# A change to a kernel

A Trainium2 kernel in raw Bass for eight cores. Each change is traced through the code before it is run; then its result is given, and at the end why.

## The inputs

From the reference program:

~~~python
D_MODEL = 1024
BATCH = 1
SEQ = 1024
DEPTH = 1
CHUNK = 64
N_META = 16
N_HEADS = 8
HEAD_DIM = 64
V_HEAD_DIM = 2 * HEAD_DIM
QK_COLS = N_HEADS * 2 * HEAD_DIM
ATTN_WIDTH = N_HEADS * V_HEAD_DIM
ROPE_DIMS = HEAD_DIM // 4
ROPE_THETA = 500000.0
Q_BLOCK = 128
NEG_INF = -1e30
CONV_WIDTH = D_MODEL
CONV_K = 31
SPLIT_IDX = [QK_COLS, 2 * QK_COLS, 2 * QK_COLS + ATTN_WIDTH,
             2 * QK_COLS + ATTN_WIDTH + 2 * CONV_WIDTH]
IN_COLS = 2 * QK_COLS + ATTN_WIDTH + 2 * CONV_WIDTH + 2 * D_MODEL
PEER_HEADS = 8
PEER_KEYS = 128
PEER_N = PEER_KEYS * PEER_KEYS
PEER_DKEY = 256
PEER_TOPK = 16
PEER_TOKEN_BLOCK = 128
LN_EPS = 1e-5
DEEPNORM_ALPHA = (2 * DEPTH) ** 0.25
DEEPNORM_BETA = (8 * DEPTH) ** -0.25
kernel_name = "hybrid_diffattn_conformer_peer_block"
~~~

The reference program's inputs, by name, type and shape, before any split over the cores:

~~~text
x: float32 [1, 1024, 1024]
meta: float32 [16, 1024]
ln_in_g: float32 [1024]
ln_in_b: float32 [1024]
w_in: float32 [1, 1024, 7168]
b_in: float32 [1, 7168]
lambda_q1: float32 [1, 64]
lambda_k1: float32 [1, 64]
lambda_q2: float32 [1, 64]
lambda_k2: float32 [1, 64]
subln_g: float32 [1, 128]
w_attn_proj: float32 [1, 1024, 1024]
dw_kernel: float32 [1, 31, 1024]
dw_bias: float32 [1, 1024]
conv_ln_g: float32 [1, 1024]
conv_ln_b: float32 [1, 1024]
w_conv_proj: float32 [1, 1024, 1024]
b_conv_proj: float32 [1, 1024]
w_out: float32 [1, 1024, 1024]
b_out: float32 [1, 1024]
ln1_g: float32 [1, 1024]
ln1_b: float32 [1, 1024]
peer_wq: float32 [1, 1024, 2048]
peer_subkeys: float32 [1, 8, 2, 128, 128]
peer_u: float32 [1, 16384, 1024]
peer_v: float32 [1, 16384, 1024]
ln2_g: float32 [1, 1024]
ln2_b: float32 [1, 1024]
~~~

## The kernel

This version passes the check below. Parts that the changes do not touch are left out, as marked.

~~~python
import math
import concourse.bass as bass
from concourse import mybir
F32 = mybir.dt.float32
F32R = mybir.dt.float32r
U32 = mybir.dt.uint32
ACT = mybir.ActivationFunctionType
ALU = mybir.AluOpType
AX = mybir.AxisListType
CORES = 8
P = 128
D = 1024
# ... lines 13 to 23 left out
KEYS = 128
# ... lines 25 to 34 left out
MASKED = -1e30
OWN = PAD
META = PAD + T
COLS = PAD + L
C_QKV = 0
C_GLU = C_QKV + 12
C_QKV2 = C_GLU + 16
C_FILL = C_QKV2 + 12
FILL_GROUPS = [("gate", 0), ("gate", 1), ("conv", 0), ("gate", 2), ("conv", 1), ("gate", 3)]
C_ATTN = C_FILL + 4 * len(FILL_GROUPS)
C_OUT = C_ATTN + 8
C_QUERY = C_OUT + 8
C_U = C_QUERY + 16
C_V = C_U + 128
# ... lines 49 to 61 stand in the diff
         (0, 1, 2, 3, 10, 11, 12, 13, 14, 15, 18, 19, 20, 21),
         (0, 1, 2, 3, 10, 11, 12, 13, 14), (0, 1, 2, 3, 10, 11, 12, 13, 14, 16, 17)]
HIGHS = [(4, 5, 6, 7, 8, 9)] * 3 + [(4, 5, 6, 7, 8)] * 2
ROPE_SLOTS = (13, 14, 15)
LENT = {13: C_FILL - 1, 14: C_FILL - 1, 15: C_FILL - 1, 16: C_V - 1, 17: C_V - 1, 18: C_FILL + 16, 19: C_FILL + 16, 20: C_FILL + 16, 21: C_FILL + 16}
SLOTS = 22
# ... lines 68 to 74 stand in the diff
            r = min(SPOTS[use], key=lambda x: last.get(x, -1))
# ... lines 76 to 81 stand in the diff
            if i not in WHOLE:
                last[h] = i
            loads[r] = loads.get(r, 0) + 1
            self.landed.append(16 * loads[r])
class Chain:
    def __init__(self, eng, sem):
        self.eng, self.sem, self.n = eng, sem, 0
    def mark(self, ins):
        ins.then_inc(self.sem, 1)
        self.n += 1
        return self.n
    def then(self, ins):
        self.eng.wait_ge(self.sem, self.mark(ins))
def row(ap, n=P):
# ... lines 96 to 100 left out
def encoder_block(nc, A, out):
    def sem(name):
        return nc.alloc_semaphore(name=name)
# ... lines 104 to 106 left out
    KB = 1024
    identity = place("identity", [P, P], 0)
    X = 512 + 64 * KB
    TAIL = X + 128 * KB
# ... lines 111 to 128 left out
    raw_slot = [place(f"raw{j}", [P, D], x) for j, x in enumerate(slot_at)]
    part_slot = [place(f"part{j}", [P, D], x, F32R) for j, x in enumerate(slot_at)]
    ring = Ring()
# ... lines 132 to 180 left out
    hot1 = place("hot1", [P, 2, BATCH, KEYS], slot_at[9])
    hot2 = place("hot2", [P, 2, BATCH, KEYS], slot_at[15])
    c_hi = place("c_hi", [P, 2, 4, P], slot_at[9], F32R)
    c_lo = place("c_lo", [P, 2, 4, P], slot_at[15], F32R)
    picks = place("picks", [P, 3, P], TAIL + 12 * KB)
# ... lines 186 to 225 left out
    at = TAIL + 13 * KB + 512
    chan = small("chan", [P, 5, KD])
    lam = small("lam", [P, 6])
    sub_g = small("sub_g", [P, 2])
    stats = small("stats", [P, 2, 6])
    mv = small("mv", [P, 2, 2])
    std = small("std", [P, 2, 2])
    negmax = small("negmax", [P, 2])
    sums = small("sums", [P, 2, 2])
    rr = small("rr", [P, 2, 2])
    o_ms = small("o_ms", [P, 5, HEADS])
    iota = small("iota", [P, KEYS])
    eps = small("eps", [P, 1])
    ln_sum = small("ln_sum", [P, 2, 3])
# ... lines 240 to 246 stand in the diff
    x_in = [sem("x_in0"), sem("x_in1")]
    x_used, ln_var, ln_std, ln_xn = sem("x_used"), sem("ln_var"), sem("ln_std"), sem("ln_xn")
    ln_tr, ln_hi, ln_lo = sem("ln_tr"), sem("ln_hi"), sem("ln_lo")
    chain, act_chain, eps_set = sem("chain"), sem("act_chain"), sem("eps_set")
    halved, mask_made, lam_sum, lam_exp = sem("halved"), sem("mask_made"), sem("lam_sum"), sem("lam_exp")
    glu_copied, glu_sum, glu_ev, u_done, u_masked = sem("glu_copied"), sem("glu_sum"), sem("glu_ev"), sem("u_done"), sem("u_masked")
    tap_done, conv_done = sem("tap_done"), sem("conv_done")
    pj, q_ev, q_rope, q_tr, q_turned, v_ev, v_meta = (sem(x) for x in ("pj", "q_ev", "q_rope", "q_tr", "q_turned",
                                                                      "v_ev", "v_meta"))
    tab_cols, tab_tr, tab_made = sem("tab_cols"), sem("tab_tr"), sem("tab_made")
    kj, k_ev, k_clear, k_rope = sem("kj"), sem("k_ev"), sem("k_clear"), sem("k_rope")
    swap_in = [sem("swap_in0"), sem("swap_in1")]
    kb_in = sem("kb_in")
    at_s, at_mx, at_ex, at_rr, at_mix = (sem("at_" + x) for x in ("s", "mx", "ex", "rr", "mix"))
    at_rest = sem("at_rest")
    at_tr, at_wt, at_o, at_oev = (sem("at_" + x) for x in ("tr", "wt", "o", "oev"))
    y_tr, y_ev, y_var, y_std, y_hat = (sem("y_" + x) for x in ("tr", "ev", "var", "std", "hat"))
    z_tr, z_s, z_hi, z_lo = (sem("z_" + x) for x in ("tr", "s", "hi", "lo"))
    tgb_in, cdb_in, ga_ev, ga_th = (sem(x) for x in ("tgb_in", "cdb_in", "ga_ev", "ga_th"))
    o_small, o_var, o_std, o_norm = (sem("o_" + x) for x in ("small", "var", "std", "norm"))
    o_biased = sem("o_biased")
    o_tr, o_hi, o_lo = (sem("o_" + x) for x in ("tr", "hi", "lo"))
    m_done, m_tr, m_hi, m_lo, m_late = (sem("m_" + x) for x in ("done", "tr", "hi", "lo", "late"))
    o_late = sem("o_late")
    ln1_in, r_var, r_std, h1_done = (sem(x) for x in ("ln1_in", "r_var", "r_std", "h1_done"))
    h_tr, h_hi, h_lo, h_all = (sem("h_" + x) for x in ("tr", "hi", "lo", "all"))
    sub_in = sem("sub_in")
    qy_ev, qy_tr, qy_tev, qy_s, qy_sev = (sem("qy_" + x) for x in ("ev", "tr", "tev", "s", "sev"))
    cv_found, cv_exp, picked, p_tr, p_ev = (sem(x) for x in ("cv_found", "cv_exp", "picked", "p_tr", "p_ev"))
    ge, g_mm, g_ev = (sem(x) for x in ("ge", "g_mm", "g_ev"))
    hot_dve, hot_act, hot_bare = (sem(x) for x in ("hot_dve", "hot_act", "hot_bare"))
    vt, cf_done, ch, cl = sem("vt"), sem("cf_done"), sem("ch"), sem("cl")
    ln2_in, f_first, f_var, f_std = (sem(x) for x in ("ln2_in", "f_first", "f_var", "f_std"))
    f_done, f_out = sem("f_done"), sem("f_out")
    ATTN_ORDER = (2, 3, 0, 1, 6, 7, 4, 5)
    OUT_ORDER = (0, 1, 4, 5, 2, 3, 6, 7)
    QKV_ORDER = (0, 1, 2, 3, 8, 9, 10, 11, 4, 5, 6, 7)
    def chunk_source(i):
        for first in (C_QKV, C_QKV2):
            if first <= i < first + 12:
                return A["weights"][first + QKV_ORDER[i - first]]
        if C_ATTN <= i < C_OUT:
            return A["weights"][C_ATTN + ATTN_ORDER[i - C_ATTN]]
        if C_OUT <= i < C_QUERY:
            return A["weights"][C_OUT + OUT_ORDER[i - C_OUT]]
        if i < C_U:
            return A["weights"][i]
        return A["u"][i - C_U] if i < C_V else A["v"][i - C_V]
    def hi(i):
        return part_slot[ring.hi[i]][:, :]
    def lo(i):
        return part_slot[ring.lo[i]][:, :]
    def raw(i):
        return raw_slot[ring.raw[i]][:, :]
# ... lines 301 to 306 left out
    AHEAD = (2, 2)
    FILL = 7
    def fill_bank(g):
        return FILL if g < len(FILL_GROUPS) - 1 else 4
    def glu_bank(x):
        return W_AT[0][0] if x % 4 == 1 else FILL
    def half_tiles(bank, f, n=P):
        return PS[:, bank, :].rearrange("p (k c) -> p k c", k=4)[:, :, 0:n]
    LN_ROWS = [P] * 8 + [PAD + M]
    def ln_cols(j):
        if j < TILES - 1:
            return [(0, P, OWN + j * P)]
        return [(0, PAD, 0), (PAD, M, META)]
    def meta_part(j, c0):
        return j == TILES - 1 and c0 == META
    def ln_bank(f):
        return 6 + f
    def scaled_by_act(b):
        return b % 3 != 2
    def batch_count(b):
        return len([x for x in range(b + 1) if scaled_by_act(x) == scaled_by_act(b)])
    def fused(x):
        return x >= 2 and x % 8 in (0, 3, 6)
    def taps_until(step):
        return 3 + 5 * step
    tap_products_made = [x for x in range(2, 2 * TAPS) if not fused(x)]
    def prod_of(x):
        return prod[tap_products_made.index(x) % len(prod)]
    def qkv_first(half):
        return C_QKV2 if half else C_QKV
    def qkv_done(eng, half, u):
        first = qkv_first(half)
        if u == 0:
            eng.wait_ge(used, first + 4)
        elif u == TILES:
            eng.wait_ge(used, first + 8)
        else:
            eng.wait_ge(pj, half * (TILES - 1) + u)
    def key_done(eng, half, h):
        if h == HALF - 1:
            eng.wait_ge(used, qkv_first(half) + 12)
# ... lines 348 to 355 left out
    with nc.Block() as block:
        @block.sync
        def _(sp):
# ... lines 359 to 362 left out
            in_rope = min(i for i in range(CHUNKS) if ring.raw[i] in ROPE_SLOTS)
            in_values = min(i for i in range(CHUNKS) if ring.raw[i] >= 18)
            for i in range(CHUNKS):
# ... lines 366 to 370 left out
                if ring.raw_before[i] is not None:
                    sp.wait_ge(used, ring.raw_before[i] + 1)
                sp.dma_start(raw(i), chunk_source(i)).then_inc(raw_in[ring.raw[i]], 16)
# ... lines 374 to 384 left out
        def _(pool):
# ... lines 386 to 397 left out
            for dst, src in ((chan[:, :, :], A["chan"]), (taps[:, :, :], A["taps"]), (hmask[:, :], A["hmask"]),
                             (lamv[:, 0, :], row(A["lambda_q1"])), (lamv[:, 1, :], row(A["lambda_k1"])),
                             (lamv[:, 2, :], row(A["lambda_q2"])), (lamv[:, 3, :], row(A["lambda_k2"])),
                             (sub_g[:, 0:1], A["subln_col"]), (iota[:, :], A["iota"])):
# ... lines 402 to 412 left out
                    for at in (0, HD):
                        for a, b in ((at, at + ROT), (at + ROT, at)):
                            pool.dma_start(k_swap[h % 2][a:a + ROT, :], kT[b:b + ROT, h, :]).then_inc(swap_in[h % 2], 16)
            swap_pairs(0)
            pool.wait_ge(at_o, HALF)
            pool.dma_start(q_bias[:, :], row(A["qk_bias"][1, 0:BANK])).then_inc(qkb_in, 16)
            swap_pairs(1)
            pool.wait_ge(used, C_FILL)
            def bias_rows(dst, name, halves, count):
                for g, half_row in zip(halves, dst):
                    pool.dma_start(half_row[:, :], row(A[name][g * BANK:g * BANK + BANK])).then_inc(count, 16)
            bias_rows(tg, "gate_bias", range(4), tgb_in)
            for dst, name, count in ((cd, "b_conv_proj", cdb_in), (v_bias, "v_bias", vb_in), (out_bias, "b_out", ln1_in),
                                     (ln1_g, "ln1_g", ln1_in), (ln1_b, "ln1_b", ln1_in)):
# ... lines 427 to 434 stand in the diff
                return nc.tensor.matmul(dst, w_lo, x_hi, start=False, stop=last)
            def project(dst, x_hi, x_lo, first_chunk, quarters=range(4), halves=None):
                for q in quarters:
# ... lines 438 to 444 stand in the diff
                        ins = three(dst, x_hi[:, k, :], x_lo[:, k, :], hi(c)[:, w], lo(c)[:, w], k == 0, k == KD - 1)
                    ins.then_inc(used, 1)
            def whole(dst, xs, c, first, last):
                pe.wait_ge(raw_in[ring.raw[c]], ring.landed[c])
                for e in range(2):
                    ins = nc.tensor.matmul(dst, xs[e], raw(c)[:, e * BANK:e * BANK + BANK], start=first and e == 0,
                                           stop=last and e == 1)
                ins.then_inc(used, 1)
            def turn_half(src, f, banks, done, count):
                pe.wait_ge(done, f + 1)
                for k in range(4):
                    ins = nc.tensor.transpose(PS[:, banks[f], k * P:k * P + P],
                                              src[:, (4 * f + k) * P:(4 * f + k + 1) * P], identity[:, :])
                ins.then_inc(count, 1)
# ... lines 459 to 468 left out
                if j:
                    pe.wait_ge(ln_lo, 2 * j)
                for f in range(2):
                    for k in range(4):
                        ins = nc.tensor.transpose(PS[:, ln_bank(f), k * P:k * P + n],
                                                  src[0:n, (4 * f + k) * P:(4 * f + k + 1) * P], identity[0:n, 0:n])
                    ins.then_inc(ln_tr, 1)
            pe.wait_ge(first_in, 48)
            def glu_piece(x):
                n = PAD + P
                if x % 4 == 1:
                    if x > 1:
                        pe.wait_ge(at_wt, 3 * (x // 4))
                elif x:
# ... lines 483 to 489 stand in the diff
                    if k == KD - 1:
                        nc.tensor.matmul(PS[:, bank, 0:n], lo(c)[:, w], hT_hi[:, k, 0:n], start=False, stop=False)
                    ins = nc.tensor.matmul(both, hi(c)[:, w], hT[:, :, k, 0:n], start=k == 0, stop=k == KD - 1)
                    if k < KD - 1:
                        nc.tensor.matmul(PS[:, bank, 0:n], lo(c)[:, w], hT_hi[:, k, 0:n], start=False, stop=False)
                ins.then_inc(used, 1)
            own_hi, own_lo = (x[:, :, OWN:OWN + P] for x in (hT_hi, hT_lo))
            def branch_piece(x):
                g, q = divmod(x, 4)
                conv = FILL_GROUPS[g][0] == "conv"
                if g == len(FILL_GROUPS) - 1:
                    pe.wait_ge(at_ex, 4 * HALF)
                elif g and q == 0:
                    pe.wait_ge(ga_ev, g)
# ... lines 504 to 510 left out
                    nc.tensor.matmul(PS[0:M, bank, :], high_rows, w_lo, start=False, stop=False)
                ins = nc.tensor.matmul(PS[0:3 * M, bank, :], both, w_hi, start=k == 0, stop=k == KD - 1)
                if k < KD - 1:
                    ins = nc.tensor.matmul(PS[0:M, bank, :], high_rows, w_lo, start=False, stop=False)
                return ins
            def qkv_unit(half, u):
                t = unit_tile(u)
                c0, n = tile_cols(t)
                bank = unit_bank(u)
                first = qkv_first(half) + (0 if u == 0 else 4)
                one = u in (0, TILES)
                if u == 4:
                    pe.wait_ge(q_ev, half + 1)
                elif u > 4:
# ... lines 525 to 531 stand in the diff
                        if t == TILES - 1:
                            ins = stacked(bank, k, hi(c)[:, w], lo(c)[:, w])
                            continue
                        ins = three(PS[0:n, bank, :], hT_hi[:, k, c0:c0 + n], hT_lo[:, k, c0:c0 + n],
                                    hi(c)[:, w], lo(c)[:, w], k == 0, k == KD - 1)
                    if one:
                        ins.then_inc(used, 1)
                if not one:
                    ins.then_inc(pj, 1)
            def turn_query_rows(half):
                pe.wait_ge(q_rope, half + 1)
                for h in range(HALF):
                    ins = nc.tensor.transpose(PS[:, 4, h * P:h * P + P], q_rows[:, h * P:h * P + P], identity[:, :])
                ins.then_inc(q_tr, 1)
# ... lines 546 to 557 left out
                        ins = nc.tensor.transpose(PS[0:TURNED, 4, i * M:i * M + M], cols[0:M, TILES - 1, :],
                                                  identity[0:M, 0:M])
                ins.then_inc(tab_tr, 1)
            def key_unit(half, h):
                if h == 0:
                    pe.wait_ge(v_ev, half * TILES + 7)
                    pe.wait_ge(q_turned, half + 1)
                    pe.wait_ge(tab_made, 3)
                elif h == 1:
                    if half:
                        pe.wait_ge(at_oev, HALF)
                        pe.wait_ge(glu_copied, 2 * KD)
                else:
                    pe.wait_ge(k_ev, half * HALF + h - 1)
# ... lines 572 to 578 stand in the diff
                        for x, (part, rows) in enumerate(((hi, hT_hi), (hi, hT_lo), (lo, hT_hi))):
                            for i, (c0, n) in enumerate(KEY_BLOCKS):
                                ins = nc.tensor.matmul(PS[:, key_bank(h) + i, 0:n], part(c)[:, w],
                                                       rows[:, k, OWN + c0:OWN + c0 + n],
                                                       start=k == 0 and x == 0, stop=k == KD - 1 and x == 2)
                    if h == HALF - 1:
                        ins.then_inc(used, 1)
                if h < HALF - 1:
                    ins.then_inc(kj, 1)
            def scores(half, h):
                g = half * HALF + h
                def run(m, i, at, last):
                    r = slice(m * HD, m * HD + HD)
                    c, n = KEY_RUNS[m][i]
# ... lines 593 to 686 left out
                    if half == 1 and h == 0:
                        pe.wait_ge(y_hat, 1)
                        pe.wait_ge(at_oev, HALF + 1)
                        turn(y_tok, (5, 6), z_tr)
            for x in range(4 * HALF + AHEAD[1] - 2, 4 * len(FILL_GROUPS)):
                branch_piece(x)
            pe.wait_ge(at_oev, HEADS)
            for f in range(2):
                pe.wait_ge(o_norm, f + 1)
                if f == 1:
                    pe.wait_ge(ga_ev, len(FILL_GROUPS) - 1)
                for k in range(HALF):
                    ins = nc.tensor.transpose(PS[:, 6 + f, k * P:k * P + P], o_all[:, f * HALF + k, :], identity[:, :])
                ins.then_inc(o_tr, 1)
# ... lines 701 to 707 stand in the diff
                                    last and k == 3)
                    ins.then_inc(used, 1)
            def late(dst, x, first_chunk, first, last):
                for e in range(2):
                    whole(dst, [x[:, 2 * e + y, :] for y in range(2)], first_chunk + e, first and e == 0, last and e == 1)
            pe.wait_ge(o_late, 1)
            late(PS[:, 0, :], oT_late, C_ATTN, True, False)
            pe.wait_ge(o_lo, 1)
            early(PS[:, 0, :], oT_hi, oT_lo, C_ATTN + 2, False, True)
            late(PS[:, 1, :], oT_late, C_ATTN + 4, True, False)
            turn_half(merged, 0, (2, 3), m_done, m_tr)
            early(PS[:, 1, :], oT_hi, oT_lo, C_ATTN + 6, False, True)
            pe.wait_ge(ga_ev, len(FILL_GROUPS))
            pe.wait_ge(m_lo, 1)
            early(PS[:, 4, :], mT_hi, mT_lo, C_OUT, True, False)
            turn_half(merged, 1, (2, 3), m_done, m_tr)
            early(PS[:, 5, :], mT_hi, mT_lo, C_OUT + 2, True, False)
            pe.wait_ge(m_late, 1)
            for f in range(2):
                late(PS[:, 4 + f, :], mT_late, C_OUT + 4 + 2 * f, False, True)
# ... lines 728 to 739 left out
                if g >= 2:
                    pe.wait_ge(qy_sev, g - 1)
                for j in range(4):
                    ins = nc.tensor.matmul(PS[:, 4 + g % 2, j * P:j * P + P], qyT[:, g % 2, j, :],
                                           sub[:, 4 * g + j, :], start=True, stop=True)
                ins.then_inc(qy_s, 1)
            pe.wait_ge(sub_in, 16)
            for g in range(4):
                if g >= 2:
                    pe.wait_ge(qy_ev, g - 1)
                project(PS[:, g % 2, :], h1T_hi, h1T_lo, C_QUERY + 4 * g, halves=h_lo)
                if g >= 1:
                    turn_query(g - 1)
                if g >= 2:
                    score_query(g - 2)
            def gate_batch(b):
                pe.wait_ge(hot_act if scaled_by_act(b) else hot_dve, batch_count(b))
                if b >= 2:
                    pe.wait_ge(g_ev, b - 1)
                for x in range(BATCH):
                    ins = nc.tensor.matmul(PS[:, b % 2, x * P:x * P + P], hot2[:, b % 2, x, :], hot1[:, b % 2, x, :],
                                           start=True, stop=True)
                ins.then_inc(g_mm, 1)
            def turn_act(b):
                pe.wait_ge(ge, b + 1)
                if b == 0:
                    pe.wait_ge(p_ev, 1)
                if b >= 2:
                    pe.wait_ge(cf_done, b - 1)
                for j in range(4):
                    ins = nc.tensor.transpose(PS[:, 2 + b % 2, j * P:j * P + P],
                                              act_tab[:, (4 * b + j) * P:(4 * b + j + 1) * P], identity[:, :])
                ins.then_inc(vt, 1)
            pe.wait_ge(h_all, 1)
            for i in range(C_V - C_U):
# ... lines 775 to 777 left out
                if C_U + i in WHOLE:
                    whole(PS[:, 6 + n % 2, :], [h1T[:, 2 * q + e, :] for e in range(2)], C_U + i, q == 0, q == 3)
                else:
                    project(PS[:, 6 + n % 2, :], h1T_hi, h1T_lo, C_U + 4 * n, [q])
                if i == 0:
                    turn_query(3)
                    score_query(2)
                elif i == 1:
                    score_query(3)
                elif i == PICKS:
                    pe.wait_ge(picked, 1)
                    for j in range(3):
                        ins = nc.tensor.transpose(PS[:, 2, j * P:j * P + P],
                                                  pick[:, j, :, :].rearrange("p h k -> p (h k)"), identity[:, :])
                    ins.then_inc(p_tr, 1)
                elif i >= COEFS and i - COEFS in (0, 2):
                    turn_act((i - COEFS) // 2)
                if i - 4 in GATES:
                    gate_batch(GATES.index(i - 4))
# ... lines 797 to 803 stand in the diff
            for b in range(KEYS // 4):
                if 2 <= b + 1 < KEYS // 4:
                    turn_act(b + 1)
                pe.wait_ge(cl, b + 1)
                for i in range(4 * b, 4 * b + 4):
                    if i < KEYS - 2:
                        second(i, 0)
                        second(i, 1).then_inc(used, 1)
            second(KEYS - 2, 0)
            second(KEYS - 1, 0).then_inc(f_first, 1)
            for i in (KEYS - 2, KEYS - 1):
                second(i, 1).then_inc(used, 1)
        @block.scalar
        def _(act):
            made = 0
            def high(upto):
                nonlocal made
                for i in range(made, min(upto, CHUNKS)):
                    if i in WHOLE:
                        continue
                    act.wait_ge(raw_in[ring.raw[i]], ring.landed[i])
                    if ring.parts_before[i] is not None:
                        act.wait_ge(used, ring.parts_before[i] + 1)
                    nc.scalar.activation(hi(i), raw(i), ACT.Copy).then_inc(hi_made, 1)
                made = max(made, min(upto, CHUNKS))
# ... lines 829 to 863 left out
            def tap_products(upto):
                nonlocal taken
                for x in range(taken, min(upto, 2 * TAPS)):
# ... lines 867 to 869 left out
                    if k and tap_products_made.index(x) >= len(prod):
                        act.wait_ge(conv_done, tap_products_made[tap_products_made.index(x) - len(prod)] - 1)
# ... lines 872 to 955 left out
            for half in range(2):
# ... lines 957 to 1011 left out
                for h in range(HALF):
# ... lines 1013 to 1034 left out
                    if half == 1 and h == 0:
# ... lines 1036 to 1041 left out
                        act.wait_ge(used, C_FILL)
# ... lines 1043 to 1048 left out
            high(C_ATTN)
            act.wait_ge(o_var, 1)
            nc.scalar.activation(o_ms[:, 1, :], o_ms[:, 1, :], ACT.Sqrt).then_inc(o_std, 1)
            high(C_ATTN + 2)
            high(C_ATTN + 3)
# ... lines 1054 to 1056 left out
            high(C_ATTN + 4)
            gate_out(len(FILL_GROUPS) - 1)
            high(C_OUT + 1)
            high_turned(mT_hi, (2, 3), m_tr, m_hi, 0.5, [0])
            high(C_OUT + 4)
# ... lines 1062 to 1067 left out
            def query_copy(g):
                act.wait_ge(used, C_QUERY + 4 * g + 4)
# ... lines 1070 to 1075 left out
                    act.wait_ge(qy_s, g - 1)
                nc.scalar.activation(qyT[:, g % 2, :, :], half_tiles(2 + g % 2, 0), ACT.Copy).then_inc(qy_tev, 1)
            def score_copy(g):
                act.wait_ge(qy_s, g + 1)
                nc.scalar.activation(s[:, 4 * g:4 * g + 4, :], half_tiles(4 + g % 2, 0), ACT.Copy).then_inc(qy_sev, 1)
            for g in range(4):
                high(C_QUERY + 4 * g + 8)
                if g == 0:
                    act.wait_ge(h_lo, 2)
                    nc.scalar.activation(h1T[:, :, :], PS[:, 6:8, :].rearrange("p f (k t) -> p (f k) t", t=P),
                                         ACT.Copy).then_inc(h_all, 1)
                query_copy(g)
                if g >= 1:
                    turned_copy(g - 1)
                if g >= 2:
                    score_copy(g - 2)
            def scale_hots(b):
                act.wait_ge(hot_bare, batch_count(b))
                for x in range(BATCH):
                    y = BATCH * b + x
                    ins = nc.scalar.activation(hot2[:, b % 2, x, :], hot2[:, b % 2, x, :], ACT.Copy,
                                               scale=picks[:, 2, y:y + 1])
                ins.then_inc(hot_act, 1)
            def gate_copy(b):
                act.wait_ge(g_mm, b + 1)
                t = BATCH * b
                nc.scalar.activation(gate_tab[:, :, t:t + BATCH], PS[:, b % 2, :].rearrange("p (t a) -> p a t", t=BATCH),
                                     ACT.Copy).then_inc(g_ev, 1)
            def high_coef(b):
                act.wait_ge(cf_done, b + 1)
                if b >= 2:
                    act.wait_ge(used, C_V + 4 * (b - 1))
                nc.scalar.activation(c_hi[:, b % 2, :, :], gate_tab[:, 4 * b:4 * b + 4, :], ACT.Copy).then_inc(ch, 1)
            for i in range(C_V - C_U):
                n, q = divmod(i, 4)
                high(C_U + i + 5)
                if q == 3:
                    act.wait_ge(used, C_U + i + 1)
                    nc.scalar.activation(act_tab[:, n * BANK:n * BANK + BANK], PS[:, 6 + n % 2, :],
                                         ACT.Gelu).then_inc(ge, 1)
                if i == 0:
                    turned_copy(3)
                    score_copy(2)
                elif i == 1:
                    score_copy(3)
                elif i == SEARCH + 20:
                    act.wait_ge(cv_found, 1)
                    nc.scalar.activation(pick[:, 2, :, :], pick[:, 2, :, :], ACT.Exp).then_inc(cv_exp, 1)
                elif i == PICKS:
                    act.wait_ge(p_tr, 1)
                    nc.scalar.activation(picks[:, :, :].rearrange("p j t -> p (j t)"), PS[:, 2, 0:3 * P],
                                         ACT.Copy).then_inc(p_ev, 1)
                elif i in (COEFS + 2, COEFS + 5):
                    high_coef((i - COEFS) // 4)
                if i - 2 in GATES and scaled_by_act(GATES.index(i - 2)):
                    scale_hots(GATES.index(i - 2))
                if i - 5 in GATES:
                    gate_copy(GATES.index(i - 5))
            for i in range(KEYS):
                high(C_V + i + 5)
                if i % 4 == 1 and 2 <= i // 4 + 1 < KEYS // 4:
                    high_coef(i // 4 + 1)
            act.wait_ge(f_var, 1)
            nc.scalar.activation(std[:, 0, 1:2], std[:, 0, 0:1], ACT.Sqrt).then_inc(f_std, 1)
        @block.vector
        def _(dve):
            c = Chain(dve, chain)
            made = 0
# ... lines 1144 to 1150 stand in the diff
                                            ALU.subtract).then_inc(lo_made, 1)
                made = max(made, min(upto, CHUNKS))
            def moments(x, n, u, count):
                nc.vector.bn_stats(stats[0:n, 0, :], x[0:n, 0:BANK])
                c.then(nc.vector.bn_stats(stats[0:n, 1, :], x[0:n, BANK:D]))
                variance(n, u, count)
            def variance(n, u, count):
                c.then(nc.vector.bn_aggr(mv[0:n, u, :], stats[0:n, :, :].rearrange("p a b -> p (a b)")))
                nc.vector.tensor_scalar(std[0:n, u, 0:1], mv[0:n, u, 1:2], LN_EPS, None, ALU.add).then_inc(count, 1)
            def norm(j):
                n, u = LN_ROWS[j], j % 2
                dst = h_own[:, :] if j == 0 else xn[0:n, u, :]
                if j < 2:
                    dve.wait_ge(x_first[u], 16)
# ... lines 1165 to 1169 left out
                nc.vector.scalar_tensor_tensor(dst, xin[0:n, u, :], mv[0:n, u, 0:1], ln_g[0:n, :], ALU.subtract,
# ... lines 1171 to 1176 left out
            def low_ln(j):
                for f in range(2):
                    dve.wait_ge(ln_hi, 2 * j + f + 1)
                    for r0, n, c0 in ln_cols(j):
# ... lines 1181 to 1183 left out
                        if meta_part(j, c0):
                            nc.vector.tensor_tensor(metaT[:, ks, 2 * M:3 * M], rows, metaT[:, ks, 0:M].bitcast(F32),
                                                    ALU.subtract)
                        ins = nc.vector.tensor_tensor(dst, rows, src.bitcast(F32), ALU.subtract)
                    ins.then_inc(ln_lo, 1)
            def low_turned(dst, high_part, banks, high_made, count, scale, halves=range(2)):
                for f in halves:
                    k = slice(4 * f, 4 * f + 4)
                    dve.wait_ge(high_made, f + 1)
                    nc.vector.scalar_tensor_tensor(dst[:, k, :], half_tiles(banks[f], f), scale,
                                                   high_part[:, k, :].bitcast(F32), ALU.mult,
                                                   ALU.subtract).then_inc(count, 1)
            def glu_add(x):
                j, value = divmod(x, 2)
                dve.wait_ge(used, C_GLU + x + 1)
# ... lines 1199 to 1241 left out
            def query_rows(half):
# ... lines 1243 to 1252 left out
                nc.vector.tensor_tensor(r1, rot[:, 0, :, :], rot[:, 1, :, :], ALU.subtract)
# ... lines 1254 to 1269 left out
            def rotate_sum(half, h, made):
                keys = kT[0:TURNED, h, :]
                dve.wait_ge(chain, made)
# ... lines 1273 to 1292 left out
            def branch_add(x):
# ... lines 1294 to 1297 left out
                dve.wait_ge(used, C_FILL + 4 * x + 4)
# ... lines 1299 to 1312 left out
            for half in range(2):
# ... lines 1314 to 1338 left out
                for h in range(HALF):
# ... lines 1340 to 1361 left out
                    elif h == 3:
                        dve.wait_ge(lam_exp, 1)
                        c.then(nc.vector.tensor_tensor(lam[:, 2:3], lam[:, 0:1], lam[:, 1:2], ALU.subtract))
# ... lines 1365 to 1380 left out
                if half:
                    dve.wait_ge(y_std, 1)
                    c.then(nc.vector.reciprocal(std[:, 0, 1:2], std[:, 0, 1:2]))
                    nc.vector.tensor_scalar(y_tok[:, :], y_tok[:, :], mv[:, 0, 0:1], std[:, 0, 1:2], ALU.subtract,
                                            ALU.mult).then_inc(y_hat, 1)
                for h in range(HALF):
# ... lines 1387 to 1401 left out
                    if half == 1 and h == 1:
                        for f in range(2):
                            k = slice(4 * f, 4 * f + 4)
                            dve.wait_ge(z_hi, f + 1)
                            nc.vector.tensor_tensor(zT_lo[:, k, :], z[:, k, :], zT_hi[:, k, :].bitcast(F32),
                                                    ALU.subtract).then_inc(z_lo, 1)
# ... lines 1408 to 1436 left out
            low(C_ATTN)
# ... lines 1438 to 1447 left out
            low(C_ATTN + 3)
            low_turned(oT_lo, oT_hi, (6, 7), o_hi, o_lo, sub_g[:, 1:2], [0])
            low(C_ATTN + 7)
# ... lines 1451 to 1454 left out
            for f in range(2):
                w = slice(f * BANK, f * BANK + BANK)
                low(C_OUT + 2 if f else C_ATTN + 8)
                dve.wait_ge(used, C_ATTN + 4 * f + 4)
                c.then(nc.vector.scalar_tensor_tensor(merged[:, w], tg[f][:, :], 1.0, PS[:, f, :], ALU.add, ALU.mult))
                nc.vector.tensor_tensor(merged[:, w], merged[:, w], cd[f][:, :], ALU.add).then_inc(m_done, 1)
                if f:
                    low(C_OUT + 4)
                else:
                    low(C_OUT + 1)
                    low_turned(mT_lo, mT_hi, (2, 3), m_hi, m_lo, 0.5, [0])
            dve.wait_ge(halved, 3)
            for f in range(2):
                w = slice(f * BANK, f * BANK + BANK)
                low(C_QUERY + f + 1)
                dve.wait_ge(used, C_OUT + 2 * f + 6)
# ... lines 1471 to 1474 left out
            for f in range(2):
                w = slice(f * BANK, f * BANK + BANK)
                c.then(nc.vector.scalar_tensor_tensor(res[:, w], res[:, w], mv[:, 0, 0:1], ln1_g[f][:, :], ALU.subtract,
# ... lines 1478 to 1503 left out
            def search(x):
# ... lines 1505 to 1529 left out
                elif x == 21:
                    nc.vector.tensor_tensor(pick[:, 2, :, :], cv[:, :, :], cv[:, :, 0:1].to_broadcast([P, HEADS, K]),
                                            ALU.subtract).then_inc(cv_found, 1)
# ... lines 1533 to 1537 left out
                    c.then(nc.vector.scalar_tensor_tensor(first, cf[:, 1, :, :], 12.0, first, ALU.subtract, ALU.max))
# ... lines 1539 to 1541 left out
                    c.then(nc.vector.tensor_tensor(cf[:, 1, :, :], at_pos[:, 0, :, :], at_pos[:, 1, :, :], ALU.subtract))
                elif x < 28:
                    j, y = divmod(x - 22, 3)
                    for k0, n in ((0, K // 2), (K // 2, K)):
                        ks, shape = slice(k0, k0 + K // 2), [P, HEADS, K // 2, n]
                        hot = e4[:, :, ks, 0:n]
                        if y == 0:
                            ins = nc.vector.tensor_tensor(hot, cf[:, j, :, ks].unsqueeze(3).to_broadcast(shape),
                                                          iota[:, 0:n].unsqueeze(1).unsqueeze(1).to_broadcast(shape),
                                                          ALU.is_equal)
# ... lines 1552 to 1555 left out
                            ins = nc.vector.tensor_reduce(pick[:, j, :, ks], hot, AX.X, ALU.add)
                    c.then(ins)
                elif x == 28:
                    dve.wait_ge(cv_exp, 1)
                    c.then(nc.vector.tensor_reduce(gs[:, 0, :], pick[:, 2, :, :], AX.X, ALU.add))
                    c.then(nc.vector.reciprocal(gs[:, 1, :], gs[:, 0, :]))
                    nc.vector.tensor_tensor(pick[:, 2, :, :], pick[:, 2, :, :],
                                            gs[:, 1, :].unsqueeze(2).to_broadcast([P, HEADS, K]),
                                            ALU.mult).then_inc(picked, 1)
            def hots(b):
                if b >= 2:
                    dve.wait_ge(g_mm, b - 1)
                t = slice(BATCH * b, BATCH * b + BATCH)
                def ones(j):
                    return (iota[:, :].unsqueeze(1).to_broadcast([P, BATCH, KEYS]),
                            picks[:, j, t].unsqueeze(2).to_broadcast([P, BATCH, KEYS]), ALU.is_equal)
                nc.vector.tensor_tensor(hot1[:, b % 2, :, :], *ones(0))
                if scaled_by_act(b):
                    nc.vector.tensor_tensor(hot2[:, b % 2, :, :], *ones(1)).then_inc(hot_bare, 1)
                else:
                    for x in range(BATCH):
                        y = BATCH * b + x
                        ins = nc.vector.tensor_scalar(hot2[:, b % 2, x, :], iota[:, :], picks[:, 1, y:y + 1],
                                                      picks[:, 2, y:y + 1], ALU.is_equal, ALU.mult)
                    ins.then_inc(hot_dve, 1)
            def coef(b):
                dve.wait_ge(vt, b + 1)
                g4 = gate_tab[:, 4 * b:4 * b + 4, :]
                nc.vector.tensor_tensor(g4, half_tiles(2 + b % 2, 0), g4, ALU.mult).then_inc(cf_done, 1)
            def low_coef(b):
                dve.wait_ge(ch, b + 1)
                nc.vector.tensor_tensor(c_lo[:, b % 2, :, :], gate_tab[:, 4 * b:4 * b + 4, :],
                                        c_hi[:, b % 2, :, :].bitcast(F32), ALU.subtract).then_inc(cl, 1)
            for i in range(C_V - C_U):
                low(C_U + i + 5)
                if i == SEARCH:
                    dve.wait_ge(qy_sev, 4)
                if SEARCH <= i < SEARCH + 23:
                    search(i - SEARCH)
                elif i == SEARCH + 23:
                    for x in range(23, 29):
                        search(x)
                if i == GATES[0]:
                    dve.wait_ge(p_ev, 1)
                if i in GATES:
                    hots(GATES.index(i))
                if i == COEFS + 1:
                    dve.wait_ge(g_ev, BATCHES)
# ... lines 1604 to 1616 left out
            for f in range(2):
                if f == 1:
                    dve.wait_ge(used, CHUNKS)
# ... lines 1620 to 1625 left out
            for f in range(2):
                w = slice(f * BANK, f * BANK + BANK)
                c.then(nc.vector.scalar_tensor_tensor(final[:, w], final[:, w], mv[:, 0, 0:1], ln2_g[:, w],
                                                      ALU.subtract, ALU.mult))
# ... lines 1630 to 1634 left out
def _layout(inputs):
# ... lines 1636 to 1651 left out
    for half in range(2):
        parts += [moving(w[:, o * D + half * BANK:o * D + half * BANK + BANK]) for o in range(3)]
        if half == 0:
            parts.append(np.stack([gate, value], axis=1).reshape(16, P, D))
# ... lines 1656 to 1661 left out
    common = {
# ... lines 1663 to 1673 left out
        "iota": np.broadcast_to(np.arange(KEYS, dtype=np.float32), (P, KEYS)),
# ... lines 1675 to 1686 left out
    for core in range(CORES):
        order = [core] + [x for x in range(CORES) if x != core]
        flat = frames.reshape(T, D)
        before = flat[core * P - PAD:core * P] if core else np.concatenate([meta[:PAD - M], meta])
# ... lines 1691 to 1699 left out
        hmask = np.ones((P, PAD), np.float32)
        if core == 0:
            hmask[:, 0:PAD - M] = 0.0
        cores.append({**common, "x": np.ascontiguousarray(frames[order]), "halo_meta": np.concatenate([before, meta]),
                      "kmask": kmask, "hmask": hmask, "rope_cos": rope(np.cos), "rope_sin": rope(np.sin)})
    return cores
def kernel(**inputs):
# ... lines 1707 to 1715 left out
    r = run_bass_kernel_spmd(nc, [{f"in_{name}": a for name, a in c.items()} for c in cores],
                             core_ids=list(range(CORES)))
    return np.concatenate([r.results[c]["out"] for c in range(CORES)]).reshape(1, T, D)
~~~

## The check

Each version is built for the chip and then run in the instruction-level simulator with its race detector on. The run must end, and the outputs must be finite and agree with the reference within bounds. A version can fail by a data race, a semaphore race, a deadlock, NaN or inf, wrong values, a read of memory that it has not written, or a refusal by the build. The simulator fills memory that was never written with NaN and refuses most reads of bytes that still belong to an earlier tile. The race detector takes semaphore waits and drains, with what follows from them, as order. Queue order serves between TensorE's matmuls and transposes, except in the row-tile case below; on another engine it does not order a compute instruction's write after an earlier compute instruction's read, whatever the distance. It also counts as data races, when nothing orders them, two engines on one PSUM bank and 32-partition quadrant, reads included; two matmuls from different row tiles of one tiling mode into one bank and quadrant; and two Pool instructions in which different Q7 cores both read or both write the same 16 partitions, the cores being counted from each operand's start partition. A wait on an engine's compute instruction covers its earlier compute instructions. Most reads of SBUF or PSUM bytes last written under another tensor's name are refused, padding included.

## Change 1, to the kernel above

~~~diff
--- before.py
+++ after.py
@@ -49,13 +49,14 @@
 CHUNKS = C_V + 128
 UGROUPS = 32
 SEARCH = 2
-PICKS = 29
+PICKS = 31
 CANDS = 4 * K + (K - 4) * 4
 BATCH = 4
 BATCHES = P // BATCH
-GATES = [32 + 13 * b // 5 for b in range(BATCHES)]
+GATES = [34 + 13 * b // 5 for b in range(BATCHES)]
 COEFS = 120
-WHOLE = [C_ATTN + x for x in (0, 1, 4, 5)] + [C_OUT + x for x in (4, 5, 6, 7)] + list(range(C_U + SEARCH + 4, C_U + SEARCH + 29))
+WHOLE = [C_ATTN + x for x in (0, 1, 4, 5)] + [C_OUT + x for x in (4, 5, 6, 7)] + [C_U + SEARCH + x for x in range(4, 31) if x not in range(5, 20, 2)]
+BY_POOL = list(range(C_U + SEARCH + 5, C_U + SEARCH + 20, 2))
 BATCHES = P // BATCH
 RUNS = [0, C_FILL, C_ATTN, C_U, C_V]
 SPOTS = [(0, 1, 2, 3, 10, 11, 12), (0, 1, 2, 3, 10, 11, 12, 13, 14, 15),
@@ -68,7 +69,7 @@
 class Ring:
     def __init__(self):
         self.raw, self.hi, self.lo, self.landed, self.made = [], [], [], [], []
-        self.raw_before, self.parts_before = [], []
+        self.raw_before, self.parts_before, self.lows = [], [], []
         last, loads = dict(LENT), {}
         for i in range(CHUNKS):
             use = len([x for x in RUNS if x <= i]) - 1
@@ -76,6 +77,7 @@
             h = min(HIGHS[use], key=lambda x: last.get(x, -1))
             self.raw.append(r), self.hi.append(h), self.lo.append(r)
             self.made.append(len([x for x in range(i + 1) if x not in WHOLE]))
+            self.lows.append(len([x for x in range(i + 1) if x not in WHOLE and (x in BY_POOL) == (i in BY_POOL)]))
             self.raw_before.append(last.get(r))
             self.parts_before.append(last.get(h))
             last[r] = i
@@ -240,7 +242,7 @@
     k_bias = small("k_bias", [P, 2, HALF])
     PS = nc.alloc_psum_tensor("ps", [P, 8, BANK], F32)
     raw_in = [sem(f"raw_in{j}") for j in range(SLOTS)]
-    hi_made, lo_made, used = sem("hi_made"), sem("lo_made"), sem("used")
+    hi_made, lo_made, lo_pool, used = sem("hi_made"), sem("lo_made"), sem("lo_pool"), sem("used")
     first_in, rope_in, mask_in, param_in = sem("first_in"), sem("rope_in"), sem("mask_in"), sem("param_in")
     qkb_in, vb_in = sem("qkb_in"), sem("vb_in")
     x_first = [sem("x_first0"), sem("x_first1")]
@@ -427,8 +429,13 @@
                 bias_rows(dst, name, range(2), count)
             pool.wait_ge(used, C_OUT + 6)
             pool.dma_start(sub[:, :, :], A["subkeys"]).then_inc(sub_in, 16)
+            for i in BY_POOL:
+                pool.wait_ge(hi_made, ring.made[i])
+                nc.gpsimd.tensor_tensor(lo(i), raw(i), hi(i).bitcast(F32), ALU.subtract).then_inc(lo_pool, 1)
         @block.tensor
         def _(pe):
+            def parts_of(c):
+                pe.wait_ge(lo_pool if c in BY_POOL else lo_made, ring.lows[c])
             def three(dst, w_hi, w_lo, x_hi, x_lo, first, last):
                 nc.tensor.matmul(dst, w_hi, x_hi, start=first, stop=False)
                 nc.tensor.matmul(dst, w_hi, x_lo, start=False, stop=False)
@@ -438,7 +445,7 @@
                     c = first_chunk + q
                     if halves is not None and q % 2 == 0:
                         pe.wait_ge(halves, q // 2 + 1)
-                    pe.wait_ge(lo_made, ring.made[c])
+                    parts_of(c)
                     for e in range(2):
                         k = 2 * q + e
                         w = slice(e * BANK, e * BANK + BANK)
@@ -483,7 +490,7 @@
                     pe.wait_ge(glu_copied, x - 1 if x % 4 == 2 else x)
                 bank = glu_bank(x)
                 c = C_GLU + x
-                pe.wait_ge(lo_made, ring.made[c])
+                parts_of(c)
                 both = PS[:, bank, 0:2 * n].rearrange("p (s t) -> p s t", s=2)
                 for k in range(KD):
                     w = slice(k * P, k * P + P)
@@ -525,7 +532,7 @@
                     pe.wait_ge(v_ev, half * TILES + u - 4)
                 for q in range(4):
                     c = first + q
-                    pe.wait_ge(lo_made, ring.made[c])
+                    parts_of(c)
                     for e in range(2):
                         k = 2 * q + e
                         w = slice(e * BANK, e * BANK + BANK)
@@ -572,7 +579,7 @@
                 for q in range(4):
                     c = qkv_first(half) + 8 + q
                     if h == 0:
-                        pe.wait_ge(lo_made, ring.made[c])
+                        parts_of(c)
                     for e in range(2):
                         k = 2 * q + e
                         w = slice(e * BANK + h * P, e * BANK + h * P + P)
@@ -701,7 +708,7 @@
             def early(dst, x_hi, x_lo, first_chunk, first, last):
                 for e in range(2):
                     c = first_chunk + e
-                    pe.wait_ge(lo_made, ring.made[c])
+                    parts_of(c)
                     for y in range(2):
                         k, w = 2 * e + y, slice(y * BANK, y * BANK + BANK)
                         ins = three(dst, x_hi[:, k, :], x_lo[:, k, :], hi(c)[:, w], lo(c)[:, w], first and k == 0,
@@ -797,7 +804,7 @@
             def second(i, f):
                 b, j = divmod(i, 4)
                 c = C_V + i
-                pe.wait_ge(lo_made, ring.made[c])
+                parts_of(c)
                 w = slice(f * BANK, f * BANK + BANK)
                 return three(PS[:, 4 + f, :], c_hi[:, b % 2, j, :], c_lo[:, b % 2, j, :], hi(c)[:, w], lo(c)[:, w],
                              i == 0, i == KEYS - 1)
@@ -1144,7 +1151,7 @@
             def low(upto):
                 nonlocal made
                 for i in range(made, min(upto, CHUNKS)):
-                    if i in WHOLE:
+                    if i in WHOLE or i in BY_POOL:
                         continue
                     dve.wait_ge(hi_made, ring.made[i])
                     nc.vector.tensor_tensor(lo(i), raw(i), hi(i).bitcast(F32),
~~~

### Trace

1. The diff, in order.
 - Constants: `PICKS` 29 to 31; `GATES` base 32 to 34; `WHOLE` in the U range becomes offsets (from C_U) 6..32 except 7,9,...,21; the new `BY_POOL` is offsets 7,9,...,21, eight chunks.
 - `Ring`: a new list `lows`, counting split chunks of the same class.
 - Semaphore `lo_pool` is added.
 - Pool: after the `sub` DMA, eight `tensor_tensor` subtracts into `lo(i)`.
 - PE: `parts_of(c)` replaces `wait_ge(lo_made, ring.made[c])` in project, glu_piece, qkv_unit, key_unit, early and second.
 - DVE: `low` skips `BY_POOL`.

2. Counts. Do the waits match the increments? DVE increments `lo_made` once per chunk neither in `WHOLE` nor in `BY_POOL`, in index order. For such a c, `lows[c]` counts x <= c with `x not in WHOLE` and `(x in BY_POOL) == False`, the same set. For offset 7 `lows` is 1, for 13 it is 4, for 21 it is 8; Pool's increments reach 1, 4, 8 in that order. Offset 33 asks `lo_made` for one more than offset 5 did, since 6..32 are whole or Pool's. DVE makes that at its step 29, `low(C_U+34)`. The counts agree.

3. `hi_made` is still `ring.made`, which counts every non-whole chunk. `high` skips only `WHOLE`, so ACT increments for the Pool chunks too. Offset 7 gets its hi at ACT step 3 (`high(C_U+8)`), offset 21 at step 17. Pool's `wait_ge(hi_made, ring.made[i])` therefore names the right increment. ACT alone raises `hi_made` and Pool alone raises `lo_pool`, so neither wait can be met by a foreign increment.

4. Could a left-out PE line still wait on `lo_made` with `ring.made`? The middle of `branch_piece` is not printed. Its chunks start at C_FILL, below C_U, where no Pool chunk has yet occurred and `made` equals `lows`. Past C_U the printed consumers are `project`, `whole` and `second`, and both split paths call `parts_of`.

5. Is Pool's in-place write ordered? `lo(i)` covers the bytes of `raw(i)`, since `self.lo.append(r)`. Before: the load waits `used >= raw_before+1`, ACT waits `raw_in`, and Pool waits `hi_made`, so both DMA and ACT's read of raw precede Pool's write. After: PE waits `lo_pool`, increments `used`, and SP waits that before reloading the slot. The hi slot is protected likewise: ACT waits `used >= parts_before+1`. Five hi slots rotate, so offset 17 reuses that of 7 and needs `used` = C_U+8, which PE gives only after `lo_pool >= 1`, after Pool's read. Offset 33 follows 21,19,17,15,13 and reuses that of 13 by the same chain.

6. Pool against itself: the Trainium skill's GPSIMD page says consecutive Pool instructions are no barrier between Q7 cores. All three operands are [P, D] starting at partition 0, so core k touches partitions 16k..16k+15 in each. No core reads another's output. Raw slots come round every nine chunks, and none of 7,9,...,21 differ by 9, so no two Pool writes share a raw slot. Each core runs its instructions in order and completion needs all eight, so the increments arrive in order.

7. Operand legality: all are in SBUF, so the PSUM ban does not apply. The operation is a two-input fp32 elementwise subtract, with float32r output and a bitcast input, the same views as DVE uses. The Trainium skill names `TENSOR_TENSOR` on GPSIMD but does not say anything specific about a float32r output there; nothing printed forbids it. DVE and Pool share SBUF ports, which the skill describes as blocking, so it costs time only.

8. Names: PE reads hi and lo under `part` names, last written by ACT and Pool under those names. `whole` reads `raw`, last written by the DMA. Offsets 31 and 32 now go through `whole`, with no lo written into their slots. Group n=1 is split, split, whole, Pool: `start` is k == 0 or `q == 0 and e == 0`, so only the first matmul of a group starts. Group n=8 starts whole at 32 (`q == 0`) and continues with split 33..35, where k = 2..7; only 35 stops. Accumulation is intact.

9. Does Pool arrive in time, or does a cycle form? Pool first needs `used >= C_OUT+6`, met before C_QUERY is consumed. PE step 7 waits `lo_pool` 1, needing ACT step 3. ACT step 3 needs `used` for an early chunk (offset 1 in rotation). ACT step 7 waits `used` C_U+8, after Pool's first part. ACT step 13 needs offset 7 consumed. All point backwards.

10. Search: ACT step 22 waits `cv_found`, made at DVE step 23, whose `low(C_U+28)` makes nothing new. DVE step 25 runs search 23..28 and waits `cv_exp` from ACT step 22. `picked` follows. PE waits it at step 31, after `whole` has incremented `used` to C_U+32. ACT step 31 takes that for its Gelu, then waits `p_tr`, then gives `p_ev`. DVE step 34 waits `p_ev`; its `low(C_U+39)` needs hi of 38, made at ACT step 34, which is past the `p_ev` increment. No cycle.

11. Gates: the first values are 34, 36, 39, 41, 44; b=31 gives 34+80=114. PE's batch falls at 118, ACT's copy at 119, both inside the 128 steps. DVE step 121 waits `g_ev` 32, reached at ACT 119. `hots(2)` at 39 waits `g_mm` 1 from PE step 38, whose lo was made at DVE 34. Slots 9 and 15 pass to `c_hi` and `c_lo` only after that `g_ev`, which follows PE's last read of the hots.

12. Could `h1T`, now read until PE step 32, be overwritten? Its placement is left out. The last whole read stays one step after `PICKS` (30 after 29, now 32 after 31), two steps before `GATES[0]`; the writes of the gate batches moved by the same two steps. `gate_copy(0)` waits `g_mm` 1 at PE step 38, which covers step 32. The search runs at unchanged steps, but its `picked` must precede PE step 31, so its writes come before that point as well as beside whole reads that already ran then. No printed line overwrites it before that last whole read.

13. Weighing: the riskiest new access is Pool's in-place write of `lo(i)` over raw. It is closed in front by `wait_ge(hi_made, ring.made[i])` and behind by `parts_of` with `lows`, then `used`. Residual risk lies in the unseen placements and in the float32r output on Pool. The forecast is a pass.

Verdict before the run: it passes the check (chance of passing: 86 in 100).

### Result

The version passed the check. It also gave the right result on a Trainium2 chip.

## Why change 1 passed

A near version deadlocked:

~~~text
DeadlockException: Deadlock detected!
simulate(): machine quiescent with 28 timeline(s) still parked — deadlock:
  core 0 I-3520: parked on SemWait { wait: SyncWait { sync_type: semaphore, id: 123, ant_name: Some("lo_made"), wait_mode: sem_ge_imm, wait_value: Some(97), wait_reg: None }, receive_overhead_ns: 29 }
  core 0 I-474: parked on SemWait { wait: SyncWait { sync_type: semaphore, id: 124, ant_name: Some("used"), wait_mode: sem_ge_imm, wait_value: Some(124), wait_reg: None }, receive_overhead_ns: 0 }
[cut]
~~~

From that version to this one (the hunks that bear on the fault; 17 others are left out):

~~~diff
--- before.py
+++ after.py
@@ -50,11 +50,12 @@
 UGROUPS = 32
 SEARCH = 2
-PICKS = 29
+PICKS = 31
 CANDS = 4 * K + (K - 4) * 4
 BATCH = 4
 BATCHES = P // BATCH
-GATES = [32 + 13 * b // 5 for b in range(BATCHES)]
+GATES = [34 + 13 * b // 5 for b in range(BATCHES)]
 COEFS = 120
-WHOLE = [C_ATTN + x for x in (0, 1, 4, 5)] + [C_OUT + x for x in (4, 5, 6, 7)] + list(range(C_U + SEARCH + 4, C_U + SEARCH + 23))
+WHOLE = [C_ATTN + x for x in (0, 1, 4, 5)] + [C_OUT + x for x in (4, 5, 6, 7)] + [C_U + SEARCH + x for x in range(4, 31) if x not in range(5, 20, 2)]
+BY_POOL = list(range(C_U + SEARCH + 5, C_U + SEARCH + 20, 2))
 BATCHES = P // BATCH
 RUNS = [0, C_FILL, C_ATTN, C_U, C_V]
~~~

The easiest place to break it was the exchange between ScalarE and VectorE around the search. ScalarE at step 22 (`SEARCH + 20`) calls `high(C_U + 27)`, so its hi parts reach offset 26, and then waits `cv_found`. VectorE gives `cv_found` in `search(21)` at step 23, but calls `low(C_U + 28)` first. If offset 27 is split, that call waits for a hi part that ScalarE makes only at step 23, and each engine waits for the other.

The new `WHOLE` covers offsets 6 to 32 except odd 7 to 21. Offset 27 is therefore whole, `low` skips it, and `search(21)` runs.

The near version's `WHOLE` ended at `C_U + SEARCH + 23`, exclusive, so offsets 25, 26 and 27 were split. The chunks before C_U give 88 lo parts and offsets 0 to 5 six more. Offsets 25, 26 and 27 are then parts 95, 96 and 97. `lo_made` 97 is the matmul's wait for offset 27. `used` 124 is C_U+28, which offset 27 would raise. Its parked waiter is likely the load of offset 36, nine raw slots later.

The rule comes from the code: each queue meets its waits in the written order. The Pool subtracts are ordered by `hi_made`, `lo_pool` and `used`.

The trace in hindsight. Step 10 decided it: "made at DVE step 23, whose low(C_U+28) makes nothing new" is exactly the condition that the near version breaks. Step 13 ranked Pool's in-place write as riskiest instead; that write was properly closed in steps 3, 5 and 6. The pass settles step 7's doubt about a float32r output on Pool: it builds, and gave the right result on the chip too. Step 12 rested on left-out placements of `h1T`, and step 4 partly on the unprinted middle of `branch_piece`; the simulator's pass finds no fault there.

To carry over. When a change alters which chunks are split, check at every wait between the two engines making the parts that the waited-for engine's preceding `low` or `high` call needs no part the waiter has yet to make.
